# A change to a kernel

A Trainium2 kernel in Tile for eight cores. Each change is traced through the code before it is run; then its result is given, and at the end why.

## The inputs

From the reference program:

~~~python
D_MODEL = 1024
BATCH = 1
SEQ = 4096
DEPTH = 1
MIX_WIDTH = D_MODEL
GLA_HEADS = 4
GLA_WIDTH = MIX_WIDTH // 2
GLA_DV = GLA_WIDTH // GLA_HEADS
GLA_DK = GLA_DV // 2
GLA_QK = GLA_HEADS * GLA_DK
GLA_GATE_RANK = 16
GLA_GATE_NORM = 16.0
GDN_HEADS = 4
GDN_WIDTH = MIX_WIDTH - GLA_WIDTH
GDN_DK = GDN_WIDTH // GDN_HEADS
GDN_DV = GDN_DK
CONV_WIDTH = 4
CHUNK = 64
LN_EPS = 1e-5
RMS_EPS = 1e-6
ALPHA = (2.0 * DEPTH) ** 0.25
BETA_INIT = (8.0 * DEPTH) ** -0.25
IN_SIZES = (
    GLA_QK,
    GLA_QK,
    GLA_WIDTH,
    GLA_GATE_RANK,
    GLA_WIDTH,
    3 * GDN_WIDTH,
    GDN_HEADS,
    GDN_HEADS,
    GDN_WIDTH,
)
IN_COLS = sum(IN_SIZES)
kernel_name = 'hymba_gla_gdn_deepnorm_adaln'
_first_inputs = setup_float32
_narrow_inputs = setup_float32
~~~

The reference program's inputs, by name, type and shape, before any split over the cores:

~~~text
x: bfloat16 [1, 4096, 1024]
c: bfloat16 [1, 1024]
w_ada: bfloat16 [1, 1024, 3072]
b_ada: bfloat16 [1, 3072]
w_in: bfloat16 [1, 1024, 3608]
gla_w_gate_up: bfloat16 [1, 16, 256]
gla_b_gate: bfloat16 [1, 256]
gla_norm_w: bfloat16 [1, 128]
gdn_conv_w: bfloat16 [1, 4, 1536]
gdn_a_log: bfloat16 [1, 4]
gdn_dt_bias: bfloat16 [1, 4]
gdn_norm_w: bfloat16 [1, 128]
w_out: bfloat16 [1, 1024, 1024]
ln_w: bfloat16 [1, 1024]
ln_b: bfloat16 [1, 1024]
~~~

## The kernel

This version passes the check below. Parts that the changes do not touch are left out, as marked.

~~~python
import numpy as np
import ml_dtypes
from concourse import bass, mybir
from concourse.libnrt import PhysicalAddress, get_dma_mask_from_physical, logical_to_physical_core_id
from concourse.kernels.custom_comms.mesh import tile_mesh_allgather_device, tile_mesh_alltoall_device
BF = mybir.dt.bfloat16
F32 = mybir.dt.float32
AF = mybir.ActivationFunctionType
OP = mybir.AluOpType
GROUPS = [list(range(8))]
ALPHA = 2.0 ** 0.25
MESH = ("core_a", "core_b", "hbm")
LEVELS = (2, 4, 8, 16, 32, 64)
def input_shard_spec():
    return {"w_ada": (None, None, MESH), "b_ada": (None, MESH)}
def _const_table():
    r = np.arange(128)
    p, f = r[:, None], r[None, :]
    eye = (p == f).astype(np.float32)
    cols = [
        ("I", eye),
        ("TRI", (p <= f).astype(np.float32)),
# ... lines 23 to 39 left out
    table = np.concatenate([np.asarray(a, np.float32) for _, a in cols], axis=1)
    return table.astype(ml_dtypes.bfloat16), offs
def kernel(tc, ins, outs):
    nc = tc.nc
    out = outs[0]
    table, offs = _const_table()
    table_d = nc.inline_tensor(table, name="const_table")
    flags_np = np.ones((8, 128, 1), np.float32)
    flags_np[0] = 0.0
    flags_d = nc.inline_tensor(flags_np, name="halo_flags")
    pid_sp = nc.sync.partition_id()
    from contextlib import ExitStack
    es = ExitStack()
    with es:
        cpool = es.enter_context(tc.sbuf_pool(name="consts", bufs=1))
        wpool = es.enter_context(tc.sbuf_pool(name="weights", bufs=1))
        hp = es.enter_context(tc.sbuf_pool(name="half", bufs=1))
        dp = es.enter_context(tc.sbuf_pool(name="dbl", bufs=2))
        psA = es.enter_context(tc.psum_pool(name="psA", bufs=3))
        drp = es.enter_context(tc.tile_pool(name="drp", bufs=1, space=bass.MemoryType.DRAM))
        psB = es.enter_context(tc.psum_pool(name="psB", bufs=3))
        psC = es.enter_context(tc.psum_pool(name="psC", bufs=2))
        cnt = [0]
        def pa(shape=(128, 512), dt=F32):
            cnt[0] += 1
            return psA.tile(list(shape), dt, name=f"pa{cnt[0]}", tag="mm")
        def pb(shape=(128, 512), dt=F32):
            cnt[0] += 1
            return psB.tile(list(shape), dt, name=f"pb{cnt[0]}", tag="mx")
        def pc_(shape=(128, 512), dt=F32):
            cnt[0] += 1
            return psC.tile(list(shape), dt, name=f"pc{cnt[0]}", tag="mc")
        mm = nc.tensor.matmul
        act = nc.scalar.activation
        V = nc.vector
        G = nc.gpsimd
        I32 = mybir.dt.int32
        def bc(ap2, n):
            return ap2.unsqueeze(1).broadcast_to([128, n, ap2.shape[1]])
        def sb(x):
            return x.unsqueeze(2).broadcast_to([128, 4, 128])
        tiny = cpool.tile([128, 128], BF, name="tiny")
        V.memset(tiny[:], 0.0)
        ct = cpool.tile([128, table.shape[1]], BF, name="ct")
        nc.sync.dma_start(out=tiny[0:8, :], in_=ins["c"][0, :].rearrange("(k p) -> k p", p=128))
        nc.scalar.dma_start(out=ct[:, 0:128], in_=table_d[:, 0:128])
        nc.scalar.dma_start(out=tiny[8:11, :], in_=ins["b_ada"][0, :].rearrange("(t p) -> t p", p=128))
        nc.scalar.dma_start(out=tiny[12:60, :], in_=ins["gdn_conv_w"][0].rearrange("j (c p) -> j c p", p=128))
        wada = hp.tile([128, 8, 384], BF, name="wada", tag="scr")
        nc.sync.dma_start(out=wada[:, 0:4], in_=ins["w_ada"][0, 0:512].rearrange("(k p) n -> p k n", p=128))
        nc.sync.dma_start(out=wada[:, 4:8], in_=ins["w_ada"][0, 512:1024].rearrange("(k p) n -> p k n", p=128))
        nw = cpool.tile([128, 2], BF, name="nw")
        def C(n):
            o, w = offs[n]
            return ct[:, o : o + w]
        I = C("I")
        halo = hp.tile([128, 1024], BF, name="halo", tag="attT0")
        G.memset(halo[:], 0.0)
        xs = []
        def load_x(h):
            xt = cpool.tile([128, 2, 1024], BF, name=f"xt{h}")
            xs.append(xt)
            base = pid_sp * 256 + h * 2048
            nc.sync.dma_start(
                out=xt[:], in_=ins["x"][0, bass.ds(base, 256), :].rearrange("(t p) n -> p t n", p=128)
            )
        load_x(0)
        flag = cpool.tile([128, 1], F32, name="flag")
        nc.sync.dma_start(out=flag[:], in_=flags_d[bass.ds(pid_sp, 1), :, :].rearrange("a p o -> p (a o)"))
        for h in range(2):
            hb = (pid_sp * 256 + (h * 2048 + 4093)) % 4096
            nc.sync.dma_start(out=halo[4 * h + 1 : 4 * h + 4, :], in_=ins["x"][0, bass.ds(hb, 3), :])
        win = ins["w_in"][0].rearrange("(k p) n -> p k n", p=128)
        wsm = wpool.tile([128, 8, 128], BF, name="wsm")
        G.memset(wsm[:], 0.0)
        nc.scalar.dma_start(out=wsm[:, :, 0:16], in_=win[:, :, 1024:1040])
        nc.scalar.dma_start(out=wsm[:, :, 32:40], in_=win[:, :, 3088:3096])
        gup = wpool.tile([128, 256], BF, name="gup")
        G.memset(gup[:], 0.0)
        nc.scalar.dma_start(out=gup[0:16, :], in_=ins["gla_w_gate_up"][0])
        nc.scalar.dma_start(out=gup[64:65, :], in_=ins["gla_b_gate"][0:1, :])
        def wload(name, a, n):
            t = wpool.tile([128, 8, n], BF, name=name, tag=name)
            nc.sync.dma_start(out=t[:], in_=win[:, :, a : a + n])
            return t
        w_k = wload("w_k", 2064, 512)
        nc.sync.dma_start(out=ct[:, 128:], in_=table_d[:, 128:])
        hd = cpool.tile([128, 8], BF, name="hd")
        nc.scalar.dma_start(out=hd[:, 0:4], in_=ins["gdn_a_log"][0, :].partition_broadcast(128))
        nc.scalar.dma_start(out=hd[:, 4:8], in_=ins["gdn_dt_bias"][0, :].partition_broadcast(128))
        w_q = wload("w_q", 1552, 512)
        w_vv = wload("w_vv", 2576, 512)
        w_qkv = [w_q, w_k, w_vv]
        w_gqk = wload("w_gqk", 0, 512)
        w_v = wload("w_v", 512, 512)
        load_x(1)
        nc.scalar.dma_start(out=nw[:, 0:1], in_=ins["gla_norm_w"][0, :].unsqueeze(1))
        nc.scalar.dma_start(out=nw[:, 1:2], in_=ins["gdn_norm_w"][0, :].unsqueeze(1))
        w_og = wpool.tile([128, 2, 8, 512], BF, name="w_og", tag="w_og")
        nc.sync.dma_start(out=w_og[:, 0], in_=win[:, :, 1040:1552])
        nc.sync.dma_start(out=w_og[:, 1], in_=win[:, :, 3096:3608])
        wo = wpool.tile([128, 8, 1024], BF, name="wout")
        nc.sync.dma_start(out=wo[:], in_=ins["w_out"][0].rearrange("(k p) n -> p k n", p=128))
        ptn = pb((128, 128), BF)
        nc.tensor.transpose(out=ptn[:], in_=tiny[:], identity=I)
        tinyT = cpool.tile([128, 64], F32, name="tinyT")
        V.tensor_copy(out=tinyT[:], in_=ptn[:, 0:64])
        c_sb = cpool.tile([128, 8], BF, name="c_sb")
        V.tensor_copy(out=c_sb[:], in_=ptn[:, 0:8])
        convf = tinyT[:, 12:60].rearrange("p (j c) -> p j c", j=4)
        pm = pb()
        for t in range(3):
            for k in range(8):
                mm(pm[:, t : t + 1], lhsT=wada[:, k, t * 128 : (t + 1) * 128], rhs=c_sb[:, k : k + 1],
                   start=(k == 0), stop=(k == 7))
        mod_m = cpool.tile([128, 3], F32, name="mod_m")
        V.tensor_tensor(out=mod_m[:], in0=pm[:, 0:3], in1=tinyT[:, 8:11], op=OP.add)
        mod = cpool.tile([128, 8, 3], F32, name="mod")
        tile_mesh_allgather_device(tc, mod[:], mod_m[:], "R p f -> S p R f", replica_groups=GROUPS)
        dg = wpool.tile([128, 12, 4, 128], BF, name="dg", tag="dg")
        def diag(cs):
            for c in cs:
                for j in range(4):
                    V.tensor_scalar(out=dg[:, c, j, :], in0=I, scalar1=convf[:, j, c : c + 1], scalar2=None, op0=OP.mult)
        nwh = cpool.tile([128, 2], F32, name="nwh")
        V.tensor_scalar(out=nwh[:], in0=nw[:], scalar1=0.5, scalar2=None, op0=OP.mult)
        n1 = {}
        for s in LEVELS[:-1]:
            n1[s] = wpool.tile([128, 8, 128], BF, name=f"n1_{s}")
            G.tensor_copy(out=n1[s][:], in_=bc(I, 8))
        n1[64] = wpool.tile([128, 8, 64], BF, name="n1_64")
        sbd = wpool.tile([128, 2, 2, 2, 128], BF, name="sbd")
        G.memset(sbd[:], 0.0)
        qbd = wpool.tile([128, 2, 2, 256], BF, name="qbd")
        G.memset(qbd[:], 0.0)
        nexpa = cpool.tile([128, 4], F32, name="nexpa")
        act(nexpa[:], hd[:, 0:4], AF.Exp)
        V.tensor_scalar(out=nexpa[:], in0=nexpa[:], scalar1=-1.0, scalar2=None, op0=OP.mult)
        modf = mod[:].rearrange("p r t -> p (r t)")
        sc1 = cpool.tile([128, 8], F32, name="sc1")
        V.tensor_scalar(out=sc1[:], in0=modf[:, 8:16], scalar1=1.0, scalar2=None, op0=OP.add)
        shf = modf[:, 0:8]
        def scale_wout():
            gcol = cpool.tile([128, 8], BF, name="gcol")
            V.tensor_scalar(out=gcol[:], in0=modf[:, 16:24], scalar1=1.0, scalar2=1.0 / ALPHA, op0=OP.add, op1=OP.mult)
            grep_ = hp.tile([128, 1024], BF, name="grep", tag="sil0")
            for n in range(2):
                pg = pc_()
                for q in range(4):
                    mm(pg[:, q * 128 : (q + 1) * 128], lhsT=gcol[:, n * 4 + q : n * 4 + q + 1].broadcast_to([128, 128]),
# ... lines 190 to 196 left out
        def rsqrt(dst, x, shape):
            rcnt[0] += 1
            xi = dp.tile([128] + list(shape), F32, name=f"rqx{rcnt[0]}", tag="rqx")
            ya = dp.tile([128] + list(shape), F32, name=f"rqa{rcnt[0]}", tag="rqa")
            yb = dp.tile([128] + list(shape), F32, name=f"rqb{rcnt[0]}", tag="rqb")
            V.tensor_scalar(out=xi[:].bitcast(I32), in0=x.bitcast(I32), scalar1=1, scalar2=None, op0=OP.logical_shift_right)
            V.tensor_scalar(out=ya[:].bitcast(I32), in0=xi[:].bitcast(I32), scalar1=-1, scalar2=0x5F3759DF,
                            op0=OP.mult, op1=OP.add)
            for sub, o in ((3.0, ya[:]), (12.0, dst)):
                if shape == (1,):
                    V.scalar_tensor_tensor(out=yb[:], in0=ya[:], scalar=x, in1=ya[:], op0=OP.mult, op1=OP.mult)
                else:
                    V.tensor_tensor(out=yb[:], in0=ya[:], in1=ya[:], op=OP.mult)
                    V.tensor_tensor(out=yb[:], in0=yb[:], in1=x, op=OP.mult)
                V.scalar_tensor_tensor(out=o, in0=yb[:], scalar=sub, in1=ya[:], op0=OP.subtract, op1=OP.mult)
        st = [dict(), dict()]
        hTs = [hp.tile([128, 8, 260], BF, name=f"hT{h}") for h in range(2)]
        qkvT = hp.tile([128, 12, 256], BF, name="qkvT")
        glaqk = hp.tile([128, 2, 2, 256], BF, name="glaqk")
        def h_transpose(h):
# ... lines 217 to 229 left out
            if h == 0:
# ... lines 231 to 233 left out
                hh = cpool.tile([128, 8, 8], F32, name="hh")
# ... lines 235 to 240 left out
        def qkv_part(h, order):
            hT = hTs[h]
            pend = []
            def conv(c, r0, r1):
# ... lines 245 to 249 left out
                th = dp.tile([128, 2, 256], BF, name=f"th{h}_{c}", tag="th")
                act(th[:], pc[:], AF.Tanh, scale=0.5)
                V.scalar_tensor_tensor(out=qkvT[:, c : c + 2, :], in0=th[:], scalar=1.0, in1=pc[:],
                                       op0=OP.add, op1=OP.mult)
                if c < 8:
                    sq = hp.tile([128, 2, 256], BF, name=f"sq{h}_{c}", tag=f"sq{c}")
                    G.tensor_tensor(out=sq[:], in0=qkvT[:, c : c + 2, :], in1=qkvT[:, c : c + 2, :], op=OP.mult)
                    st[h][f"sq{c}"] = sq
            for c in order:
                raws = []
                for e in range(2):
                    pr = pa((128, 260))
                    w = w_qkv[c // 4]
                    cc = (c + e) % 4
                    for k in range(8):
                        mm(pr[:], lhsT=w[:, k, cc * 128 : (cc + 1) * 128], rhs=hT[:, k, 0:260], start=(k == 0), stop=(k == 7))
                    raw = dp.tile([128, 260], BF, name=f"raw{h}_{c + e}", tag=f"raw{e}")
                    act(raw[:], pr[:], AF.Copy)
# ... lines 268 to 275 left out
        def gqk(h):
            S, hT = st[h], hTs[h]
            for i, o in ((1, 256), (0, 0)):
                pt = pa((128, 2, 256))
                for g in range(2):
                    for k in range(8):
                        mm(pt[:, g, :], lhsT=w_gqk[:, k, o + g * 128 : o + (g + 1) * 128], rhs=hT[:, k, 4:260],
                           start=(k == 0), stop=(k == 7))
                    if g == 0:
                        yield
                act(glaqk[:, i], pt[:], AF.Copy)
                yield
        def vproj(h):
            S, hT = st[h], hTs[h]
            if h == 0:
                vt = hp.tile([128, 2, 512], BF, name="vt0")[:]
            else:
                dgl = wpool.tile([128, 12, 4, 128], BF, name="dgl", tag="dg")[:].rearrange("p a b c -> p (a b c)")
# ... lines 294 to 296 left out
            for t in range(2):
                pv = pa()
                for k in range(8):
                    mm(pv[:], lhsT=hT[:, k, 4 + t * 128 : 4 + (t + 1) * 128], rhs=w_v[:, k, :], start=(k == 0), stop=(k == 7))
# ... lines 301 to 304 left out
        def ogproj(h):
            S, hT = st[h], hTs[h]
            if h == 0:
                sil = hp.tile([128, 2, 2, 512], BF, name="sil0", tag="sil0")[:]
            else:
                sil = late["ln"][:, 0:4, :].rearrange("p (a b) n -> p a b n", a=2)
            S["sil"] = sil
            for t in range(2):
                for e in range(2):
                    w = w_og[:, e]
                    po = pa()
                    for k in range(8):
                        mm(po[:], lhsT=hT[:, k, 4 + t * 128 : 4 + (t + 1) * 128], rhs=w[:, k, :], start=(k == 0), stop=(k == 7))
                        if k == 3:
                            yield
                    th = dp.tile([128, 512], BF, name=f"tg{h}_{e}_{t}", tag="th")
                    act(th[:], po[:], AF.Tanh, scale=0.5)
                    V.scalar_tensor_tensor(out=sil[:, t, e, :], in0=th[:], scalar=1.0, in1=po[:], op0=OP.add, op1=OP.mult)
                    yield
        def small_gates(h):
            S, hT = st[h], hTs[h]
            ps = pa()
            for k in range(8):
                mm(ps[:, 0:256], lhsT=wsm[:, k, :], rhs=hT[:, k, 4:260], start=(k == 0), stop=(k == 7))
            smT = hp.tile([128, 256], BF, name=f"smT{h}", tag="smT")
            act(smT[:], ps[:, 0:256], AF.Identity, bias=C("E64"))
            yield
            pab = pc_((128, 2, 8))
            for t in range(2):
                mm(pab[:, t, :], lhsT=smT[:, t * 128 : (t + 1) * 128], rhs=I[:, 32:40], start=True, stop=True)
            pz = pc_((128, 2, 256))
            for g in range(2):
                mm(pz[:, g, :], lhsT=gup[:, g * 128 : (g + 1) * 128], rhs=smT[:], start=True, stop=True)
            scr = hp.tile([128, 6160], BF, name=f"scr{h}", tag="scr")
            pos = [0]
            def carve(shape, dt):
                n = int(np.prod(shape)) * (2 if dt == F32 else 1)
                ap = scr[:, pos[0] : pos[0] + n]
                pos[0] += n
                assert pos[0] <= 6160
                if dt == F32:
                    ap = ap.bitcast(F32)
                if len(shape) > 1:
                    names = "abcd"[: len(shape)]
                    ap = ap.rearrange("p (" + " ".join(names) + ") -> p " + " ".join(names),
                                      **{k: v for k, v in zip(names, shape)})
                return ap
            az = carve([520], F32)
            b16 = carve([512], F32)
# ... lines 354 to 358 left out
            GT = carve([2, 4, 128], BF)
            S["GT"] = GT
            S["az"] = scr[:, 0:512].rearrange("p (a b c) -> p a b c", a=2, b=2)
            xa = dp.tile([128, 2, 4], F32, name=f"xa{h}", tag="xa")
            V.tensor_tensor(out=xa[:], in0=pab[:, :, 0:4], in1=bc(hd[:, 4:8], 2), op=OP.add)
            tb = dp.tile([128, 2, 4], F32, name=f"tb{h}", tag="tb")
            act(tb[:], pab[:, :, 4:8], AF.Tanh, scale=0.5)
            act(az[:, 0:512], pz[:].rearrange("p g t -> p (g t)"), AF.Abs)
            act(az[:, 512:520], xa[:].rearrange("p t h -> p (t h)"), AF.Abs)
            act(az, az, AF.Exp, scale=-1.0)
            act(az, az, AF.Ln, bias=1.0)
            yield
            sp = dp.tile([128, 8], F32, name=f"sp{h}", tag="sp")
            V.scalar_tensor_tensor(out=sp[:], in0=xa[:].rearrange("p t h -> p (t h)"), scalar=0.0, in1=az[:, 512:520],
                                   op0=OP.max, op1=OP.add)
            gb = dp.tile([128, 2, 4], BF, name=f"gb{h}", tag="gb")
            V.tensor_tensor(out=gb[:], in0=sp[:].rearrange("p (t h) -> p t h", t=2), in1=bc(nexpa[:], 2), op=OP.mult)
            gf = gb[:].rearrange("p t h -> p (t h)")
            gf32 = dp.tile([128, 8], F32, name=f"gf32{h}", tag="gf32")
            V.tensor_copy(out=gf32[:], in_=gf)
            for p in range(8):
                V.tensor_scalar(out=GT[:, p // 4, p % 4, :], in0=C("TRI"), scalar1=gf32[:, p : p + 1], scalar2=None, op0=OP.mult)
            be = dp.tile([128, 2, 4], F32, name=f"be{h}", tag="be")
            V.tensor_scalar(out=be[:], in0=tb[:], scalar1=0.5, scalar2=0.5, op0=OP.mult, op1=OP.add)
            S["be"] = be
            ls = az[:, 0:512]
# ... lines 385 to 393 left out
            ed = dp.tile([128, 3, 2, 4], F32, name=f"ed{h}", tag="ed")
# ... lines 395 to 397 left out
            for t in range(2):
# ... lines 399 to 402 left out
                L = hp.tile([128, 4, 128], BF, name=f"L{h}{t}", tag=f"L{t}")
# ... lines 404 to 406 left out
            for t in range(2):
# ... lines 408 to 410 left out
                LT = hp.tile([128, 4, 128], BF, name=f"LT{h}{t}", tag=f"LT{t}")
# ... lines 412 to 415 left out
                Et = hp.tile([128, 4, 128], BF, name=f"E{h}{t}", tag=f"E{t}")
# ... lines 417 to 423 left out
            def fl(t):
                return t.rearrange("p g t -> p (g t)")
# ... lines 426 to 429 left out
            dec = hp.tile([128, 2, 2], F32, name=f"dec{h}", tag=f"dec{h}")
# ... lines 431 to 433 left out
        def gla_local(h):
            S = st[h]
# ... lines 436 to 441 left out
            if h == 0:
                attT = hp.tile([128, 1024], BF, name="attT0", tag="attT0")[:].rearrange("p (a b c) -> p a b c", a=2, b=4)
                qb = hp.tile([128, 2, 256], BF, name="qb0")[:]
                upd = hp.tile([128, 2, 2, 128], BF, name="upd0")[:]
# ... lines 446 to 477 left out
            EX = hp.tile([128, 8, 228], BF, name=f"EX{h}", tag="EX")
            S["EX"] = EX
            dd = dp.tile([128, 2], F32, name=f"dd{h}", tag="dd")
# ... lines 481 to 490 left out
        GX = hp.tile([128, 2, 8, 128], BF, name="GX")
        Z = hp.tile([128, 8, 128], BF, name="Z")[:]
        mix0 = hp.tile([128, 8192], BF, name="mix0", tag="mix0")
        RHS = mix0[:, 0:2048].rearrange("p (a b c) -> p a b c", a=2, b=4)
        qE = hp.tile([128, 2, 4, 128], BF, name="qE")
        M0 = hp.tile([128, 4, 128], BF, name="M0")
        GA, X = GX[:, 0], GX[:, 1]
        def split(tl, s, par):
            return tl.rearrange("p q (b e s) -> p q b e s", e=2, s=s)[:, :, :, par, :]
        def slots(h):
            S = st[h]
            S["slot0"] = wpool.tile([128, 8, 512], BF, name="slot0", tag="w_q")[:].rearrange("p a b -> p (a b)")
            S["slot1"] = wpool.tile([128, 8, 512], BF, name="slot1", tag="w_k")[:].rearrange("p a b -> p (a b)")
        def gdn_local(h):
            S = st[h]
            ed, be = S["ed"], S["be"]
            if h == 0:
                KQ = mix0[:, 2048:4096].rearrange("p (a b c) -> p a b c", a=2, b=4)
                UW = mix0[:, 4096:6144].rearrange("p (a b c) -> p a b c", a=2, b=4)
                MTQ = mix0[:, 6144:8192].rearrange("p (z a b c) -> p z a b c", z=2, a=2, b=4)
            else:
                sl0, sl1 = S["slot0"], S["slot1"]
                KQ = sl0[:, 0:2048].rearrange("p (a b c) -> p a b c", a=2, b=4)
                UW = sl0[:, 2048:4096].rearrange("p (a b c) -> p a b c", a=2, b=4)
                MTQ = sl1[:, 0:2048].rearrange("p (z a b c) -> p z a b c", z=2, a=2, b=4)
            if h == 0:
                B0 = hp.tile([128, 4, 128], BF, name="B00")[:]
# ... lines 518 to 527 left out
            ssk = dp.tile([128, 2, 4], F32, name=f"ssk{h}", tag="ssk")
            V.tensor_scalar(out=ssk[:], in0=pss[:, :, 4:8], scalar1=4e-6, scalar2=None, op0=OP.add)
            rk2 = dp.tile([128, 2, 4], F32, name=f"rk2{h}", tag="rk2")
            V.reciprocal(out=rk2[:], in_=ssk[:])
            brk2 = dp.tile([128, 2, 4], F32, name=f"brk2{h}", tag="brk2")
            V.tensor_tensor(out=brk2[:], in0=be[:], in1=rk2[:], op=OP.mult)
            nb = dp.tile([128, 2, 4], F32, name=f"nb{h}", tag="nb")
            V.tensor_scalar(out=nb[:], in0=brk2[:], scalar1=-1.0, scalar2=None, op0=OP.mult)
            for t in range(2):
# ... lines 537 to 540 left out
                L = S["L"][t]
# ... lines 542 to 547 left out
            c2 = dp.tile([128, 2, 4], F32, name=f"c2{h}", tag="c2")
# ... lines 549 to 555 left out
            def side():
# ... lines 557 to 579 left out
                epsq = hp.tile([128, 2, 4], F32, name=f"epsq{h}")
                V.tensor_scalar(out=epsq[:], in0=pss[:], scalar1=4e-6, scalar2=1e-6 * 128 * 256, op0=OP.add, op1=OP.mult)
                S["epsq"] = epsq
                rk = dp.tile([128, 2, 4], F32, name=f"rk{h}", tag="rk")
                rsqrt(rk[:], ssk[:], (2, 4))
                c1 = dp.tile([128, 2, 4], F32, name=f"c1{h}", tag="c1")
# ... lines 586 to 599 left out
                def odd(q0, q1):
                    return n1[s][:, q0:q1, :].unsqueeze(2) if last else split(n1[s][:], s, 1)[:, q0:q1]
# ... lines 602 to 656 left out
            EX = S["EX"]
            for q in range(2):
                pc = pb((128, 2, 256))
                for e in range(2):
                    hh = 2 * q + e
# ... lines 662 to 669 left out
        def exchange(h):
            S = st[h]
            EV = hp.tile([128, 8, 228], BF, name=f"EV{h}", tag="EV")
            S["EV"] = EV
            tile_mesh_alltoall_device(tc, EV[:], S["EX"][:], "R p S f -> S p R f", replica_groups=GROUPS)
        ST = [hp.tile([128, 9, 96], BF, name=f"ST{h}") for h in range(2)]
        V.memset(ST[0][:, 0, :], 0.0)
        def chain(h):
            S = st[h]
            EV, T = S["EV"], ST[h]
            if h == 1:
                V.tensor_copy(out=T[:, 0, :], in_=ST[0][:, 8, :])
            dcol = hp.tile([128, 8], F32, name=f"dc{h}", tag="dcol")
            V.tensor_copy(out=dcol[:], in_=EV[:, :, 224])
            for c in range(8):
                if c == 7:
                    back(h)
                    if h == 1:
                        break
                pS = pb((128, 64))
                mm(pS[:], lhsT=EV[:, c, 0:128], rhs=T[:, c, 0:64], start=True, stop=True)
                V.tensor_tensor(out=T[:, c + 1, 0:64], in0=pS[:], in1=EV[:, c, 128:192], op=OP.add)
                V.scalar_tensor_tensor(out=T[:, c + 1, 64:96], in0=T[:, c, 64:96], scalar=dcol[:, c : c + 1],
                                       in1=EV[:, c, 192:224], op0=OP.mult, op1=OP.add)
                yield
        def back(h):
            S = st[h]
            BK = hp.tile([128, 8, 96], BF, name=f"BK{h}", tag="BK")
            S["BK"] = BK
            tile_mesh_alltoall_device(tc, BK[:], ST[h][:, 0:8, :], "R p S f -> S p R f", replica_groups=GROUPS)
        def states(h):
            S = st[h]
            BK = S["BK"]
            S["S0"] = [BK[:, 2 * hh : 2 * hh + 2, 0:64] for hh in range(4)]
            S1 = hp.tile([128, 2, 256], BF, name=f"S1{h}", tag="sq4")[:].rearrange("p a b -> p (a b)").rearrange("p (a b) -> p a b", a=4)
            S["S1"] = [S1[:, hh, :] for hh in range(4)]
            p1 = pb((128, 4, 128))
            for hh in range(4):
                mm(p1[:, hh, :], lhsT=S["MT"][:, 0, hh, :], rhs=S["S0"][hh], start=True, stop=True)
            V.tensor_tensor(out=S1, in0=p1[:], in1=S["B0"], op=OP.add)
            for g2 in range(2):
                sl = slice(64 * g2, 64 * g2 + 64)
                bk = BK[sl, :, 64:96].rearrange("p (g i) f -> p g i f", g=2)
                G.tensor_copy(out=sbd[sl, 0, :, g2, :].rearrange("p g (i f) -> p g i f", i=4), in_=bk)
                for g in range(2):
                    V.scalar_tensor_tensor(out=sbd[sl, 1, g, g2, :].rearrange("p (i f) -> p i f", i=4), in0=bk[:, g],
                                           scalar=S["dec"][sl, 0, g : g + 1],
                                           in1=S["upd"][sl, 0, g, :].rearrange("p (i f) -> p i f", i=4),
                                           op0=OP.mult, op1=OP.add)
        def outputs(h):
            S = st[h]
            states(h)
            yield
            oscs = [wpool.tile([128, 8, 512], BF, name=f"osc{h}{t}", tag=("w_vv", "w_gqk")[t])[:].rearrange("p a b -> p (a b)")
                    for t in range(2)]
            for t in range(2):
                osc = oscs[t]
                px, py_, pz_ = ((pc_, pa, pa), (pc_, pa, pa), (pb, pa, pa), (pc_, pb, pb))[2 * h + t]
                pd = px((128, 4, 128))
                for hh in range(4):
                    mm(pd[:, hh, :], lhsT=S["KQ"][:, t, hh, 128:256], rhs=S["UW"][:, t, hh, 0:128], start=True, stop=False)
                    mm(pd[:, hh, :], lhsT=S["QpT"][:, t, hh, :], rhs=S[f"S{t}"][hh], start=False, stop=True)
                pg = px((128, 4, 128))
                for g in range(2):
                    mm(pg[:, 2 * g : 2 * g + 2, :], lhsT=S["qb"][:, g, t * 128 : (t + 1) * 128], rhs=sbd[:, t, g, :, :],
                       start=True, stop=False)
                    for e in range(2):
                        hh = 2 * g + e
                        mm(pg[:, hh, :], lhsT=S["attT"][:, t, hh, :], rhs=S["vt"][:, t, hh * 128 : (hh + 1) * 128],
                           start=False, stop=(e == 1))
                ss = dp.tile([128, 8], F32, name=f"ss{h}{t}", tag="ss")
                junk = dp.tile([128, 128], BF, name=f"jk{h}{t}", tag="junk")
                for hh in range(4):
                    act(junk[:], pd[:, hh, :], AF.Square, accum_out=ss[:, 4 + hh : 5 + hh])
                for hh in range(4):
                    act(junk[:], pg[:, hh, :], AF.Square, accum_out=ss[:, hh : hh + 1])
                yield
                rs = dp.tile([128, 8], F32, name=f"rs{h}{t}", tag="rs")
                V.tensor_scalar(out=rs[:, 0:4], in0=ss[:, 0:4], scalar1=2.0, scalar2=64e-6 * 256, op0=OP.mult, op1=OP.add)
                V.scalar_tensor_tensor(out=rs[:, 4:8], in0=ss[:, 4:8], scalar=2.0, in1=S["epsq"][:, t, :],
                                       op0=OP.mult, op1=OP.add)
                rsqrt(rs[:], rs[:], (8,))
                yield
                y = osc[:, 0:1024].rearrange("p (a b) -> p a b", a=8)
                for i in range(8):
                    src = pg if i < 4 else pd
                    V.scalar_tensor_tensor(out=y[:, i, :], in0=src[:, i % 4, :], scalar=rs[:, i : i + 1],
                                           in1=S["sil"][:, t, i // 4, (i % 4) * 128 : (i % 4 + 1) * 128],
                                           op0=OP.mult, op1=OP.mult)
                yield
                yield
                py = py_((128, 8, 128), BF)
                for i in range(8):
                    nc.tensor.transpose(out=py[:, i, :], in_=y[:, i, :], identity=I)
                yT = osc[:, 1024:2048].rearrange("p (a b) -> p a b", a=8)
                for i in range(2):
                    act(yT[:, 4 * i : 4 * i + 4, :], py[:, 4 * i : 4 * i + 4, :], AF.Copy, scale=nwh[:, i : i + 1])
                yield
                st6 = dp.tile([128, 2, 6], F32, name=f"st6{h}{t}", tag="st6")
                pzs = []
                for n in range(2):
                    pz = pz_()
                    pzs.append(pz)
                    mm(pz[:], lhsT=I, rhs=xs[h][:, t, n * 512 : (n + 1) * 512], start=True, stop=False)
                    for k in range(8):
                        mm(pz[:], lhsT=yT[:, k, :], rhs=wo[:, k, n * 512 : (n + 1) * 512], start=False, stop=(k == 7))
                        if k == 3:
                            yield
                    V.bn_stats(out=st6[:, n, :], in_=pz[:])
                    yield
                mv = dp.tile([128, 2], F32, name=f"mv{h}{t}", tag="mv")
                V.bn_aggr(out=mv[:], in_=st6[:].rearrange("p a b -> p (a b)"))
                rstd = dp.tile([128, 1], F32, name=f"rstd{h}{t}", tag="rstd")
                V.tensor_scalar(out=mv[:, 1:2], in0=mv[:, 1:2], scalar1=256.0, scalar2=256.0 * 1e-5 / (ALPHA * ALPHA),
                                op0=OP.mult, op1=OP.add)
                rsqrt(rstd[:], mv[:, 1:2], (1,))
                nmu = dp.tile([128, 1], F32, name=f"nmu{h}{t}", tag="nmu")
                V.scalar_tensor_tensor(out=nmu[:], in0=mv[:, 0:1], scalar=-1.0, in1=rstd[:], op0=OP.mult, op1=OP.mult)
                zn = osc[:, 2048:3072]
                ob = osc[:, 3072:4096]
                for n in range(2):
                    ns = slice(n * 512, (n + 1) * 512)
                    act(zn[:, ns], pzs[n][:], AF.Identity, bias=nmu[:], scale=rstd[:])
                V.tensor_tensor(out=ob, in0=zn, in1=late["w"], op=OP.mult)
                V.tensor_tensor(out=ob, in0=ob, in1=late["b"], op=OP.add)
                yield
                send_out(h, t, ob)
                yield
        POOL, SP = mybir.EngineType.Pool, mybir.EngineType.SP
        def send_out(h, t, ob):
            rows = out[0, h * 2048 : (h + 1) * 2048, :].rearrange("(s t p) n -> t s p n", s=8, t=2, p=128)[t]
            if h == 0:
                recv = drp.tile([8, 128, 1024], BF, name=f"evo{h}{t}")
                slot = lambda r: recv[r]
            else:
                if t == 0:
                    recv = wpool.tile([128, 2, 8, 512], BF, name="recv0", tag="w_og")
                    flat = recv[:].rearrange("p a b c -> p (a b c)")
                else:
                    recv = hp.tile([128, 8192], BF, name="recv1", tag="mix0")
                    flat = recv[:]
                slot = lambda r: flat[:, r * 1024 : (r + 1) * 1024]
            nc.sync.dma_start(out=rows[0], in_=ob)
            with tc.collective(replica_groups=GROUPS, shared_outs=[recv[:]], sems=1, stream=f"out{h}{t}") as cc:
                (sem,) = cc.sems
                for arm in tc.SwitchCoreId([POOL, SP], n=128):
                    rank = arm.logical % 8
                    phys = [logical_to_physical_core_id(arm.logical - rank + r) for r in range(8)]
                    if rank == 0:
                        cc.wait_entry_barrier(synchronizes=[recv[:]])
                        inc = sum(bin(get_dma_mask_from_physical(phys[r], phys[0])).count("1") for r in range(1, 8))
                        cc.wait_inc(sem, inc, acquire=[recv[:]])
                        if h == 0:
                            for r in range(1, 8):
                                nc.sync.dma_start(out=rows[r], in_=slot(r))
                        else:
                            nc.sync.dma_start(out=rows[1:8].rearrange("s p n -> p s n"),
                                              in_=flat[:, 1024:8192].rearrange("p (s n) -> p s n", s=7))
                    else:
                        pa_ = PhysicalAddress.from_phys(phys[0])
                        cc.remote_dma(slot(rank), ob, remote_sem=sem, pid=pa_.pnc, routing_id=pa_.rid,
                                      dma_engine_mask=get_dma_mask_from_physical(phys[rank], phys[0]))
        late = {}
        def late_loads():
            tl = wpool.tile([128, 8, 512], BF, name="late", tag="w_v")
            late["ln"] = tl
            late["w"] = tl[:, 4:6, :].rearrange("p a b -> p (a b)")
            late["b"] = tl[:, 6:8, :].rearrange("p a b -> p (a b)")
            nc.sync.dma_start(out=late["w"], in_=ins["ln_w"][0, :].partition_broadcast(128))
            nc.sync.dma_start(out=late["b"], in_=ins["ln_b"][0, :].partition_broadcast(128))
            yield
        def run(level, gen):
            with tc.high_priority(offset=tc.cur_priority - level * 4000):
                for _ in gen:
                    pass
        def once(fn, *args):
            fn(*args)
            yield
        run(1, once(diag, (4, 5, 6, 7)))
        run(1, h_transpose(0))
        run(2, small_gates(0))
        run(2, qkv_part(0, (4, 6)))
        with tc.issue_after(st[0]["h_last"].ins):
            run(3, once(diag, (0, 1, 2, 3)))
            run(4, once(diag, (8, 9, 10, 11)))
        run(4, qkv_part(0, (0, 2, 8, 10)))
        run(6, h_transpose(1))
        run(5, gqk(0))
        run(5, vproj(0))
        run(5, gla_local(0))
        run(5, scale_wout())
        run(3, gdn_local(0))
        run(3, once(exchange, 0))
        run(6, small_gates(1))
        run(6, qkv_part(1, (4, 6)))
        run(7, qkv_part(1, (0, 2, 8, 10)))
        run(3, chain(0))
        run(8, gqk(1))
        run(8, vproj(1))
        slots(1)
        run(8, gla_local(1))
        run(3, gdn_local(1))
        run(3, once(exchange, 1))
        run(10, late_loads())
        run(10, ogproj(0))
        run(10, outputs(0))
        run(12, ogproj(1))
        run(3, chain(1))
        run(9, outputs(1))
~~~

## The check

Each version is built for the chip and then run in the instruction-level simulator with its race detector on. The run must end, and the outputs must be finite and agree with the reference within bounds. A version can fail by a data race, a semaphore race, a deadlock, NaN or inf, wrong values, a read of memory that it has not written, or a refusal by the build. The simulator fills memory that was never written with NaN and refuses most reads of bytes that still belong to an earlier tile. Tile gives a tile its slot at its first write; tiles of one tag take their slots in the order in which the code first writes them, while other ready work may be reordered; a deadlock over slots is found when the kernel is built. The race detector takes semaphore waits and drains, with what follows from them, as order. Queue order serves between TensorE's matmuls and transposes, except in the row-tile case below; on another engine it does not order a compute instruction's write after an earlier compute instruction's read, whatever the distance. It also counts as data races, when nothing orders them, two engines on one PSUM bank and 32-partition quadrant, reads included; two matmuls from different row tiles of one tiling mode into one bank and quadrant; and two Pool instructions in which different Q7 cores both read or both write the same 16 partitions, the cores being counted from each operand's start partition. A wait on an engine's compute instruction covers its earlier compute instructions. Most reads of SBUF or PSUM bytes last written under another tensor's name are refused, padding included.

## Change 1, to the kernel above

~~~diff
--- before.py
+++ after.py
@@ -103,13 +103,19 @@
             nc.sync.dma_start(
                 out=xt[:], in_=ins["x"][0, bass.ds(base, 256), :].rearrange("(t p) n -> p t n", p=128)
             )
-        load_x(0)
-        flag = cpool.tile([128, 1], F32, name="flag")
-        nc.sync.dma_start(out=flag[:], in_=flags_d[bass.ds(pid_sp, 1), :, :].rearrange("a p o -> p (a o)"))
         for h in range(2):
             hb = (pid_sp * 256 + (h * 2048 + 4093)) % 4096
             nc.sync.dma_start(out=halo[4 * h + 1 : 4 * h + 4, :], in_=ins["x"][0, bass.ds(hb, 3), :])
+        flag = cpool.tile([128, 1], F32, name="flag")
+        nc.sync.dma_start(out=flag[:], in_=flags_d[bass.ds(pid_sp, 1), :, :].rearrange("a p o -> p (a o)"))
+        load_x(0)
         win = ins["w_in"][0].rearrange("(k p) n -> p k n", p=128)
+        def wload(name, a, n):
+            t = wpool.tile([128, 8, n], BF, name=name, tag=name)
+            nc.sync.dma_start(out=t[:], in_=win[:, :, a : a + n])
+            return t
+        w_k = wload("w_k", 2064, 512)
+        nc.sync.dma_start(out=ct[:, 128:], in_=table_d[:, 128:])
         wsm = wpool.tile([128, 8, 128], BF, name="wsm")
         G.memset(wsm[:], 0.0)
         nc.scalar.dma_start(out=wsm[:, :, 0:16], in_=win[:, :, 1024:1040])
@@ -118,12 +124,6 @@
         G.memset(gup[:], 0.0)
         nc.scalar.dma_start(out=gup[0:16, :], in_=ins["gla_w_gate_up"][0])
         nc.scalar.dma_start(out=gup[64:65, :], in_=ins["gla_b_gate"][0:1, :])
-        def wload(name, a, n):
-            t = wpool.tile([128, 8, n], BF, name=name, tag=name)
-            nc.sync.dma_start(out=t[:], in_=win[:, :, a : a + n])
-            return t
-        w_k = wload("w_k", 2064, 512)
-        nc.sync.dma_start(out=ct[:, 128:], in_=table_d[:, 128:])
         hd = cpool.tile([128, 8], BF, name="hd")
         nc.scalar.dma_start(out=hd[:, 0:4], in_=ins["gdn_a_log"][0, :].partition_broadcast(128))
         nc.scalar.dma_start(out=hd[:, 4:8], in_=ins["gdn_dt_bias"][0, :].partition_broadcast(128))
@@ -315,7 +315,7 @@
                     po = pa()
                     for k in range(8):
                         mm(po[:], lhsT=hT[:, k, 4 + t * 128 : 4 + (t + 1) * 128], rhs=w[:, k, :], start=(k == 0), stop=(k == 7))
-                        if k == 3:
+                        if k in (1, 3, 5):
                             yield
                     th = dp.tile([128, 512], BF, name=f"tg{h}_{e}_{t}", tag="th")
                     act(th[:], po[:], AF.Tanh, scale=0.5)
@@ -716,19 +716,24 @@
                                            scalar=S["dec"][sl, 0, g : g + 1],
                                            in1=S["upd"][sl, 0, g, :].rearrange("p (i f) -> p i f", i=4),
                                            op0=OP.mult, op1=OP.add)
-        def outputs(h):
+        def outputs(h, lead):
             S = st[h]
             states(h)
             yield
             oscs = [wpool.tile([128, 8, 512], BF, name=f"osc{h}{t}", tag=("w_vv", "w_gqk")[t])[:].rearrange("p a b -> p (a b)")
                     for t in range(2)]
-            for t in range(2):
+            def tile(t):
                 osc = oscs[t]
-                px, py_, pz_ = ((pc_, pa, pa), (pc_, pa, pa), (pb, pa, pa), (pc_, pb, pb))[2 * h + t]
+                px, py_, pz_ = ((pc_, pa, pa), (pb, pb, pc_), (pb, pb, pa), (pc_, pb, pc_))[2 * h + t]
                 pd = px((128, 4, 128))
                 for hh in range(4):
                     mm(pd[:, hh, :], lhsT=S["KQ"][:, t, hh, 128:256], rhs=S["UW"][:, t, hh, 0:128], start=True, stop=False)
                     mm(pd[:, hh, :], lhsT=S["QpT"][:, t, hh, :], rhs=S[f"S{t}"][hh], start=False, stop=True)
+                ss = dp.tile([128, 8], F32, name=f"ss{h}{t}", tag="ss")
+                junk = dp.tile([128, 128], BF, name=f"jk{h}{t}", tag="junk")
+                for hh in range(4):
+                    act(junk[:], pd[:, hh, :], AF.Square, accum_out=ss[:, 4 + hh : 5 + hh])
+                yield
                 pg = px((128, 4, 128))
                 for g in range(2):
                     mm(pg[:, 2 * g : 2 * g + 2, :], lhsT=S["qb"][:, g, t * 128 : (t + 1) * 128], rhs=sbd[:, t, g, :, :],
@@ -737,17 +742,13 @@
                         hh = 2 * g + e
                         mm(pg[:, hh, :], lhsT=S["attT"][:, t, hh, :], rhs=S["vt"][:, t, hh * 128 : (hh + 1) * 128],
                            start=False, stop=(e == 1))
-                ss = dp.tile([128, 8], F32, name=f"ss{h}{t}", tag="ss")
-                junk = dp.tile([128, 128], BF, name=f"jk{h}{t}", tag="junk")
-                for hh in range(4):
-                    act(junk[:], pd[:, hh, :], AF.Square, accum_out=ss[:, 4 + hh : 5 + hh])
                 for hh in range(4):
                     act(junk[:], pg[:, hh, :], AF.Square, accum_out=ss[:, hh : hh + 1])
                 yield
                 rs = dp.tile([128, 8], F32, name=f"rs{h}{t}", tag="rs")
-                V.tensor_scalar(out=rs[:, 0:4], in0=ss[:, 0:4], scalar1=2.0, scalar2=64e-6 * 256, op0=OP.mult, op1=OP.add)
                 V.scalar_tensor_tensor(out=rs[:, 4:8], in0=ss[:, 4:8], scalar=2.0, in1=S["epsq"][:, t, :],
                                        op0=OP.mult, op1=OP.add)
+                V.tensor_scalar(out=rs[:, 0:4], in0=ss[:, 0:4], scalar1=2.0, scalar2=64e-6 * 256, op0=OP.mult, op1=OP.add)
                 rsqrt(rs[:], rs[:], (8,))
                 yield
                 y = osc[:, 0:1024].rearrange("p (a b) -> p a b", a=8)
@@ -764,6 +765,7 @@
                 yT = osc[:, 1024:2048].rearrange("p (a b) -> p a b", a=8)
                 for i in range(2):
                     act(yT[:, 4 * i : 4 * i + 4, :], py[:, 4 * i : 4 * i + 4, :], AF.Copy, scale=nwh[:, i : i + 1])
+                yield
                 yield
                 st6 = dp.tile([128, 2, 6], F32, name=f"st6{h}{t}", tag="st6")
                 pzs = []
@@ -773,7 +775,7 @@
                     mm(pz[:], lhsT=I, rhs=xs[h][:, t, n * 512 : (n + 1) * 512], start=True, stop=False)
                     for k in range(8):
                         mm(pz[:], lhsT=yT[:, k, :], rhs=wo[:, k, n * 512 : (n + 1) * 512], start=False, stop=(k == 7))
-                        if k == 3:
+                        if k % 2 == 1 and k < 7:
                             yield
                     V.bn_stats(out=st6[:, n, :], in_=pz[:])
                     yield
@@ -787,14 +789,26 @@
                 V.scalar_tensor_tensor(out=nmu[:], in0=mv[:, 0:1], scalar=-1.0, in1=rstd[:], op0=OP.mult, op1=OP.mult)
                 zn = osc[:, 2048:3072]
                 ob = osc[:, 3072:4096]
-                for n in range(2):
-                    ns = slice(n * 512, (n + 1) * 512)
-                    act(zn[:, ns], pzs[n][:], AF.Identity, bias=nmu[:], scale=rstd[:])
+                act(zn[:, 0:512], pzs[0][:], AF.Identity, bias=nmu[:], scale=rstd[:])
+                if h == 1:
+                    V.tensor_scalar(out=zn[:, 512:1024], in0=pzs[1][:], scalar1=rstd[:], scalar2=nmu[:], op0=OP.mult, op1=OP.add)
+                else:
+                    act(zn[:, 512:1024], pzs[1][:], AF.Identity, bias=nmu[:], scale=rstd[:])
                 V.tensor_tensor(out=ob, in0=zn, in1=late["w"], op=OP.mult)
                 V.tensor_tensor(out=ob, in0=ob, in1=late["b"], op=OP.add)
-                yield
                 send_out(h, t, ob)
                 yield
+            g0, g1 = tile(0), tile(1)
+            for i in range(lead):
+                next(g0)
+                yield
+            live = [g1, g0]
+            while live:
+                for g in list(live):
+                    if next(g, "end") == "end":
+                        live.remove(g)
+                    else:
+                        yield
         POOL, SP = mybir.EngineType.Pool, mybir.EngineType.SP
         def send_out(h, t, ob):
             rows = out[0, h * 2048 : (h + 1) * 2048, :].rearrange("(s t p) n -> t s p n", s=8, t=2, p=128)[t]
@@ -803,31 +817,30 @@
                 slot = lambda r: recv[r]
             else:
                 if t == 0:
-                    recv = wpool.tile([128, 2, 8, 512], BF, name="recv0", tag="w_og")
-                    flat = recv[:].rearrange("p a b c -> p (a b c)")
+                    recv = wpool.tile([128, 8192], BF, name="recv0", tag="w_og")
                 else:
                     recv = hp.tile([128, 8192], BF, name="recv1", tag="mix0")
-                    flat = recv[:]
-                slot = lambda r: flat[:, r * 1024 : (r + 1) * 1024]
-            nc.sync.dma_start(out=rows[0], in_=ob)
-            with tc.collective(replica_groups=GROUPS, shared_outs=[recv[:]], sems=1, stream=f"out{h}{t}") as cc:
-                (sem,) = cc.sems
+                slot = lambda r: recv[:, r * 1024 : (r + 1) * 1024]
+            nc.scalar.dma_start(out=rows[0], in_=ob)
+            with tc.collective(replica_groups=GROUPS, shared_outs=[recv[:]], sems=2, stream=f"out{h}{t}") as cc:
                 for arm in tc.SwitchCoreId([POOL, SP], n=128):
                     rank = arm.logical % 8
                     phys = [logical_to_physical_core_id(arm.logical - rank + r) for r in range(8)]
                     if rank == 0:
                         cc.wait_entry_barrier(synchronizes=[recv[:]])
-                        inc = sum(bin(get_dma_mask_from_physical(phys[r], phys[0])).count("1") for r in range(1, 8))
-                        cc.wait_inc(sem, inc, acquire=[recv[:]])
-                        if h == 0:
-                            for r in range(1, 8):
-                                nc.sync.dma_start(out=rows[r], in_=slot(r))
-                        else:
-                            nc.sync.dma_start(out=rows[1:8].rearrange("s p n -> p s n"),
-                                              in_=flat[:, 1024:8192].rearrange("p (s n) -> p s n", s=7))
+                        for sem, lo, hi in ((cc.sems[0], 1, 4), (cc.sems[1], 4, 8)):
+                            inc = sum(bin(get_dma_mask_from_physical(phys[r], phys[0])).count("1") for r in range(lo, hi))
+                            part = recv[lo:hi] if h == 0 else recv[:, lo * 1024 : hi * 1024]
+                            cc.wait_inc(sem, inc, acquire=[part])
+                            if h == 0:
+                                for r in range(lo, hi):
+                                    nc.sync.dma_start(out=rows[r], in_=slot(r))
+                            else:
+                                nc.sync.dma_start(out=rows[lo:hi].rearrange("s p n -> p s n"),
+                                                  in_=part.rearrange("p (s n) -> p s n", s=hi - lo))
                     else:
                         pa_ = PhysicalAddress.from_phys(phys[0])
-                        cc.remote_dma(slot(rank), ob, remote_sem=sem, pid=pa_.pnc, routing_id=pa_.rid,
+                        cc.remote_dma(slot(rank), ob, remote_sem=cc.sems[0 if rank < 4 else 1], pid=pa_.pnc, routing_id=pa_.rid,
                                       dma_engine_mask=get_dma_mask_from_physical(phys[rank], phys[0]))
         late = {}
         def late_loads():
@@ -842,6 +855,17 @@
             with tc.high_priority(offset=tc.cur_priority - level * 4000):
                 for _ in gen:
                     pass
+        def chainit(*gens):
+            for g in gens:
+                yield from g
+        def alternate(*gens):
+            live = list(gens)
+            while live:
+                for g in list(live):
+                    if next(g, "end") == "end":
+                        live.remove(g)
+                    else:
+                        yield
         def once(fn, *args):
             fn(*args)
             yield
@@ -871,8 +895,19 @@
         run(3, gdn_local(1))
         run(3, once(exchange, 1))
         run(10, late_loads())
-        run(10, ogproj(0))
-        run(10, outputs(0))
-        run(12, ogproj(1))
-        run(3, chain(1))
-        run(9, outputs(1))
+        og0, og1, o0 = ogproj(0), ogproj(1), outputs(0, 4)
+        def pull(gen, n):
+            for _ in range(n):
+                if next(gen, "end") == "end":
+                    break
+        with tc.manual_schedule(engines={mybir.EngineType.PE}):
+            pull(og0, 6)
+            for _ in chain(1):
+                pull(og0, 1)
+            pull(og0, 99)
+            pull(o0, 5)
+            for i, _ in enumerate(o0):
+                if i % 3 == 0 and i < 24:
+                    pull(og1, 1)
+            for _ in outputs(1, 4):
+                pull(og1, 1)
~~~

### Trace

1. Hunks in order.
 - Loads: the halo DMAs, `flag` and `load_x(0)` swap order; `wload`, `w_k` and the rest of `ct` move above `wsm`.
 - `ogproj`: yields at k in (1, 3, 5).
 - `outputs(h, lead)`: body becomes generator `tile(t)`; PSUM pools per (h, t) change; the `pd` squares precede `pg`; the two `rs` writes swap; extra yields; for h=1 the second half of `zn` moves to VectorE; tile 0 and tile 1 interleave.
 - `send_out`: `rows[0]` goes out on the scalar queue; two semaphores; `recv0` is [128, 8192]; two waits, over slots 1-3 and 4-7.
 - Helpers `chainit` and `alternate` are added and not called.
 - Tail: `chain(1)` now precedes `outputs(0)`; a manual PE order interleaves `og0`, `chain(1)`, `o0`, `og1` and `outputs(1)`.

2. Loads. `G.memset(halo[:], 0.0)` still stands above the halo DMAs, so the rows written by DMA follow the memset in the trace. `win` is defined above `wload`, and `wload` above `w_k`. `load_x(0)` still appends to `xs` before `load_x(1)`, so `xs[0]` is h=0. No byte loses its writer: `ct[:, 0:128]` and `ct[:, 128:]` are both loaded, and `I` needs only the first.

3. Yield counts. `ogproj` yields 3+1 per (t, e), 16 in all. `chain(1)` yields for c=0..6, 7 times, then calls `back(1)` and breaks. `tile` yields: after the `pd` squares 1, the `pg` squares 2, rsqrt 3, `y` 4 and 5, `yT` 6 and 7, then 4 per n up to 15, and after `send_out` 16. `outputs` gives 1+4+28 = 33.
 og0 gets 6+7 pulls, then the rest by `pull(og0, 99)`. Since `yield` gives None, `next(g, "end") == "end"` is true only at exhaustion.

4. Does `outputs(0)` read `sil` before it is written? og0 is exhausted before `pull(o0, 5)`, so no.
 For h=1, o0 has 28 yields left; i=0,3,...,21 give 8 pulls of og1, finishing (t=0, e=0) and (t=0, e=1). `outputs(1, 4)` writes tile 0's `y` on its fifth yield; `sil[:, 0]` is done. og1 pulls 9-16 follow the first 8 yields. Tile 1 runs at yields 6 (s1), 8 (s2), 10 (s3) and 12 (s4, the `y`). Pull 16 has already traced the last `sil[:, 1]` write, four yields ahead. `S["sil"]` is set at og1's first pull, and `late["ln"]` by `run(10, late_loads())`.

5. Is `w_og` still read when `recv0` takes its tag? `send_out(1, 0)` is in tile 0's step 16, long after yield 8. og1's reads are all traced by then, and PE work before it does not need `recv0`. Size is 8192*2 bytes per partition, as for `w_og`.

6. `BK` is the hard one: tag "BK", `hp` has bufs=1, and `back(1)` is now traced before `states(0)` reads BK0. Can this lock up? BK1's first write must wait until BK0 is released. BK0's readers are `states(0)` (matmuls on `S0`, the `sbd` copies and VectorE updates) and tile 0's `pd`, which takes `S[f"S{t}"]` with t=0. Those stand after `chain(1)` in the PE order. Do they need BK1? `chain(1)` ends at `back(1)` with `break`; its seven matmuls read EV1 and ST[1] only. The first reader of BK1 is `states(1)`, after all of o0. So the chain is: chain(1) matmuls, og0, states(0), pd of tile 0, BK0 released, the BK1 exchange, states(1). No edge goes back. The fixed order covers only PE, so the exchange may be placed later as other ready work goes ahead. First writes keep code order, BK0 then BK1.

7. Would collective order make a cycle? If `back(1)` must precede the `out00` collective, it waits for readers in `states(0)` and tile 0 step 1, all before `send_out(0, 0)`. None needs `out00`. The order stays acyclic.

8. Does `chain(1)` ahead of o0 need a slot held by h=0 tiles that o0 reads? EX and EV are consumed by `exchange(0)` and `chain(0)`. `attT0`, `qb0`, `upd0`, `vt0`, `B00` and the `KQ`, `UW` and `MTQ` parts of `mix0` are of h=0, with h=1 counterparts in `dgl` or slot0/slot1 where printed. `dec{h}` and `epsq{h}` are per h. `S1` has tag sq4, and S1 of h=1 follows o0. Parts of `gla_local` and `side` are left out, so nothing is claimed of those.

9. PSUM, PE order fixed; psA 3, psB 3, psC 2.
 - o0: `p1` in psB; tile 0's pd, pg fill psC until its `y`, which comes in the lead. Tile 1's pd, pg take psB at i=0 and 2, and its py takes psB at i=10, after `p1` is read by the S1 add.
 - psA: og1's first po (i=0 to 9), py0 at i=3, pz0 n=0 at i=7: three slots. og1's second po starts after i=12 and n=1 of pz0 at i=15; the first po and py0 are released by ACT and VectorE work that depends only on earlier PE work. Peak three.
 - psC: tile 1's two pz at i=14 and 22, with pd0 and pg0 gone.
 - `outputs(1)`: p1, pd, pg in psB; tile 1's pd, pg in psC after h=0's pz are read into `zn`; py in psB after the `y`; pz0 in psA with og1 finished; pz1 in psC after y of tile 1. Every wait points backward.

10. Do the interleaved accumulations disturb each other? The Trainium skill's PSUM page says `first_mm` clears the whole bank over the written quadrants. A half-done `pz` and a half-done `po` are different live tiles, thus different banks. Within `pd` each head closes its group before the next starts; finished values keep their data.

11. ss, junk, rs, st6, mv, rstd and nmu each have at most two live, for t=0 and t=1; h=1's come after o0 ends. The rq tags are used and finished within one step. `osc` of h=1 follows o0's last read.

12. New VectorE op: `in0=pzs[1]` is the single PSUM tensor, and `rstd` and `nmu` are both fp32 [128, 1]; the Trainium skill's VectorE page requires two pointer scalars to share a dtype. It gives z*rstd + nmu with nmu = -mean*rstd, equal to the ACT form. The output is bf16 in SBUF.

13. Semaphores. Senders choose `cc.sems[0 if rank < 4 else 1]`; the waits sum the mask bits over ranks 1-3 and 4-7. Each semaphore has only its own senders, and each full sum covers all of them. The reads after each wait touch only that range: `rows[lo:hi]` with `part`, of [128, 3072] and [128, 4096] for h=1. Slot 0 is never read. `rows[0]` on the scalar queue is disjoint from the other rows.

14. Weighing. No fault follows from the printed lines. The riskiest access is the BK1 exchange traced ahead of BK0's readers; it is closed by the `break` after `back(h)`, since nothing before `states(1)` needs BK1. The remaining doubt is the builder's manual order and left-out tags. Forecast: the version should pass.

Verdict before the run: it passes the check (chance of passing: 79 in 100).

### Result

The version passed the check.

## Why change 1 passed

A near version deadlocked:

~~~text
concourse.bass_interp.DeadlockException: Deadlock detected!
Tile recv0_2527 (needed by I-2530, InstRemoteDMABroadcastHostgenTriggerAnt from kernel.py::825) is waiting for a slot of tag 'w_og' of pool 'weights' (bufs=1); all of that tag's slots are held by w_og_164.
Tile recv1_2761 (needed by I-2764, InstRemoteDMABroadcastHostgenTriggerAnt from kernel.py::825) is waiting for a slot of tag 'mix0' of pool 'half' (bufs=1); all of that tag's slots are held by mix0_239.
Tile S11_2186 (needed by I-2192, InstTensorTensor from kernel.py::709) is waiting for a slot of tag 'sq4' of pool 'half' (bufs=1); all of that tag's slots are held by S10_2153.
[cut]
~~~

From that version to this one:

~~~diff
--- before.py
+++ after.py
@@ -725,5 +725,5 @@
             def tile(t):
                 osc = oscs[t]
-                px, py_, pz_ = ((pc_, pa, pa), (pc_, pa, pa), (pb, pa, pa), (pc_, pb, pb))[2 * h + t]
+                px, py_, pz_ = ((pc_, pa, pa), (pb, pb, pc_), (pb, pb, pa), (pc_, pb, pc_))[2 * h + t]
                 pd = px((128, 4, 128))
                 for hh in range(4):
@@ -896,15 +896,18 @@
         run(3, once(exchange, 1))
         run(10, late_loads())
-        fill = chainit(ogproj(0), alternate(outputs(0, 4), ogproj(1)))
-        def pull(n):
+        og0, og1, o0 = ogproj(0), ogproj(1), outputs(0, 4)
+        def pull(gen, n):
             for _ in range(n):
-                next(fill, None)
+                if next(gen, "end") == "end":
+                    break
         with tc.manual_schedule(engines={mybir.EngineType.PE}):
-            pull(6)
+            pull(og0, 6)
             for _ in chain(1):
-                pull(1)
-            pull(6)
+                pull(og0, 1)
+            pull(og0, 99)
+            pull(o0, 5)
+            for i, _ in enumerate(o0):
+                if i % 3 == 0 and i < 24:
+                    pull(og1, 1)
             for _ in outputs(1, 4):
-                pull(1)
-            for _ in fill:
-                pass
+                pull(og1, 1)
~~~

The likeliest break was the hand-fixed TensorE order against the one-slot tags that both halves share. `S1` has tag `sq4` in pool `half` (`bufs=1`), so the second half's `S1` (`S11`) needs every reader of the first half's `S10` finished. The last such reader is the `pd` matmul of `outputs(0)`, tile 1. Here `for i, _ in enumerate(o0):` runs `outputs(0)` to its end before `for _ in outputs(1, 4):` starts, so that matmul is ahead on TensorE.

The near version prevented this. After 6+7+6 pulls only two yields of `outputs(0)` were out. Pulls then alternated with `ogproj(1)`, so `outputs(0)` tile 1's `pd` came at pull 27, after yield 8 of `outputs(1)`. Yield 6 already holds `outputs(1)` tile 1's `pd`, which reads `S11`. That `pd` needed the VectorE add that writes `S11`, and that add waited for a slot that only a later TensorE matmul could free. The message gives the slot wait: `S11_2186`, needed by an `InstTensorTensor`, waits for `sq4`, held by `S10_2153`; the TensorE order comes from the code. The `recv0` and `recv1` waits are likely downstream. The PSUM pool line also differs; the printed part of the message names no PSUM tag.

The rule comes from the code and the message: a slot is freed only after all its readers, and manual order is fixed. Draining `o0` also keeps `states(1)` from rewriting the single `sbd` before `outputs(0)` reads it (not run).

On a chip. No chip run of this version is shown, and a pass in the simulator leaves that open.

The trace in hindsight. The forecast was right. Step 8 holds the deciding fact, "S1 of h=1 follows o0", but only in a clause; it does not trace the single `sq4` slot or what an early `outputs(1)` would do. Step 14 ranks the `BK` reuse as riskiest, while the neighbouring run broke on `sq4`. The recounted yields (16, 7, 16 per tile, 33), the i values and the PSUM peaks agree with the code. No step's conclusion is false, but step 14 credits the `break` wrongly: an eighth matmul of `chain(1)` would also read only EV1 and ST[1], so what closes the `BK` reuse is the reason the step then gives, that nothing before `states(1)` needs BK1. Step 8 set aside parts of `gla_local` and `side` that are left out, and step 7 reasoned about collective order conditionally. The pass settles, for the build and the simulator, step 14's doubt about the manual order and the left-out tags.

To carry over. When a manual TensorE order interleaves two halves that share one-slot tags, check that each first-half tile's last TensorE reader comes before the first TensorE instruction that needs the second half's tile of that tag.
